# Full-height PE transposes for the sample-token tile of the attention probabilities and of the reciprocal rows, with a GpSimd zero fill of the spare probability rows

A Trainium2 kernel in raw Bass, reviewed for correctness before it was run.

## The reference

~~~python
import jax, jax.numpy as jnp
from jax import lax
import numpy as np
D_MODEL = 1024
BATCH = 1
SEQ = 512
DEPTH = 1
DEC_BATCH = 1
DEC_SEQ = 64
PAST_LEN = 256
CHUNK = 64
Q_BLOCK = 128
N_MEM = 256
FOX_HEADS = 8
FOX_HEAD_DIM = 64
FOX_WIDTH = FOX_HEADS * FOX_HEAD_DIM
MLA_HEADS = 8
MLA_NOPE_DIM = 64
MLA_ROPE_DIM = 32
MLA_V_DIM = 64
MLA_WIDTH = MLA_HEADS * MLA_V_DIM
MLA_Q_RANK = 384
MLA_KV_RANK = 256
MIX_WIDTH = FOX_WIDTH + MLA_WIDTH
MEM_HEADS = 4
MEM_HEAD_DIM = 128
MEM_WIDTH = MEM_HEADS * MEM_HEAD_DIM
D_FF = -(-8 * D_MODEL // (3 * 256)) * 256
ROPE_THETA = 10000.0
RMS_EPS = 1e-6
FORGET_BIAS_INIT = 3.0
FOX_SCALE = FOX_HEAD_DIM ** -0.5
MLA_SCALE = (MLA_NOPE_DIM + MLA_ROPE_DIM) ** -0.5
MEM_SCALE = MEM_HEAD_DIM ** -0.5
IN_SPLITS = (FOX_WIDTH, FOX_WIDTH, FOX_WIDTH, FOX_HEADS, MLA_Q_RANK, MLA_KV_RANK, MLA_ROPE_DIM)
IN_WIDTH = 3 * FOX_WIDTH + FOX_HEADS + MLA_Q_RANK + MLA_KV_RANK + MLA_ROPE_DIM
kernel_name = "hybrid_fox_mla_streaming_step"
def rms_norm(x, g):
    xf = x.astype(jnp.float32)
    y = xf * lax.rsqrt(jnp.mean(xf * xf, axis=-1, keepdims=True) + RMS_EPS)
    return (y * g.astype(jnp.float32)).astype(x.dtype)
def rope_tables(pos):
    half = MLA_ROPE_DIM // 2
    inv = ROPE_THETA ** (-jnp.arange(half, dtype=jnp.float32) / half)
    ang = pos.astype(jnp.float32)[:, None] * inv[None, :]
    return jnp.cos(ang), jnp.sin(ang)
def apply_rope(x, cos, sin):
    xf = x.astype(jnp.float32)
    x1, x2 = jnp.split(xf, 2, axis=-1)
    return jnp.concatenate([x1 * cos - x2 * sin, x2 * cos + x1 * sin], axis=-1).astype(x.dtype)
def attend(q, k, v, q_pos, k_pos, scale, unit, q_bias=None, k_bias=None):
    s = jnp.einsum("bqhd,bkhd->bhqk", q, k).astype(jnp.float32) * scale
    if q_bias is not None:
        s = s + jnp.swapaxes(q_bias, 1, 2)[..., :, None] - jnp.swapaxes(k_bias, 1, 2)[..., None, :]
    visible = (k_pos[None, :] // unit) <= (q_pos[:, None] // unit)
    s = jnp.where(visible, s, -jnp.inf)
    p = jax.nn.softmax(s, axis=-1).astype(v.dtype)
    return jnp.einsum("bhqk,bkhd->bqhd", p, v)
def attend_blocks(q, k, v, q_pos, k_pos, scale, unit, q_bias=None, k_bias=None):
    B, T, H, dk = q.shape
    nb = T // Q_BLOCK
    qb = jnp.swapaxes(q.reshape(B, nb, Q_BLOCK, H, dk), 0, 1)
    pb = q_pos.reshape(nb, Q_BLOCK)
    if q_bias is None:
        out = lax.map(lambda a: attend(a[0], k, v, a[1], k_pos, scale, unit), (qb, pb))
    else:
        bb = jnp.swapaxes(q_bias.reshape(B, nb, Q_BLOCK, H), 0, 1)
        out = lax.map(lambda a: attend(a[0], k, v, a[1], k_pos, scale, unit, a[2], k_bias), (qb, pb, bb))
    return jnp.swapaxes(out, 0, 1).reshape(B, T, H, v.shape[-1])
def project_mixers(h, pos, w_in, b_f, g_cq, w_uq, g_ckv):
    B, T, _ = h.shape
    z = h @ w_in
    offs = np.cumsum(IN_SPLITS)[:-1].tolist()
    q_f, k_f, v_f, f_logit, c_q, c_kv, k_r = jnp.split(z, offs, axis=-1)
    fox_q = q_f.reshape(B, T, FOX_HEADS, FOX_HEAD_DIM)
    fox_k = k_f.reshape(B, T, FOX_HEADS, FOX_HEAD_DIM)
    fox_v = v_f.reshape(B, T, FOX_HEADS, FOX_HEAD_DIM)
    logf = jax.nn.log_sigmoid((f_logit + b_f).astype(jnp.float32))
    cos, sin = rope_tables(pos)
    q_m = (rms_norm(c_q, g_cq) @ w_uq).reshape(B, T, MLA_HEADS, MLA_NOPE_DIM + MLA_ROPE_DIM)
    q_nope, q_rope = jnp.split(q_m, [MLA_NOPE_DIM], axis=-1)
    mla_q = jnp.concatenate([q_nope, apply_rope(q_rope, cos[:, None, :], sin[:, None, :])], axis=-1)
    ckv = rms_norm(c_kv, g_ckv)
    kr = apply_rope(k_r, cos, sin)
    return fox_q, fox_k, fox_v, logf, mla_q, ckv, kr
def mla_keys_values(ckv, kr, w_ukv):
    B, S, _ = ckv.shape
    kv = (ckv @ w_ukv).reshape(B, S, MLA_HEADS, MLA_NOPE_DIM + MLA_V_DIM)
    k_nope, v = jnp.split(kv, [MLA_NOPE_DIM], axis=-1)
    k = jnp.concatenate([k_nope, jnp.broadcast_to(kr[:, :, None, :], (B, S, MLA_HEADS, MLA_ROPE_DIM))], axis=-1)
    return k, v
def memory_kv(mem, g_mem_src, w_mk, w_mv):
    B, M, _ = mem.shape
    m = rms_norm(mem, g_mem_src)
    return ((m @ w_mk).reshape(B, M, MEM_HEADS, MEM_HEAD_DIM),
            (m @ w_mv).reshape(B, M, MEM_HEADS, MEM_HEAD_DIM))
def trunk_layer(x, pos, mem_k, mem_v, past, w):
    (g_mix, w_in, b_f, g_cq, w_uq, g_ckv, w_ukv, g_fox_out, g_mla_out, w_o,
     g_mem, w_mq, w_mo, g_ffn, w_gate, w_up, w_down) = w
    B, T, _ = x.shape
    h = rms_norm(x, g_mix)
    fox_q, fox_k, fox_v, logf, mla_q, ckv, kr = project_mixers(h, pos, w_in, b_f, g_cq, w_uq, g_ckv)
    if past is None:
        cum = jnp.cumsum(logf, axis=1)
        fox_o = attend_blocks(fox_q, fox_k, fox_v, pos, pos, FOX_SCALE, 1, cum, cum)
        mk, mv = mla_keys_values(ckv, kr, w_ukv)
        mla_o = attend_blocks(mla_q, mk, mv, pos, pos, MLA_SCALE, CHUNK)
    else:
        c_fk, c_fv, c_lf, c_ckv, c_kr = past
        P = c_fk.shape[1]
        k_pos = jnp.arange(P + T, dtype=jnp.int32)
        cum = jnp.cumsum(jnp.concatenate([c_lf.astype(jnp.float32), logf], axis=1), axis=1)
        fox_o = attend(fox_q, jnp.concatenate([c_fk, fox_k], axis=1), jnp.concatenate([c_fv, fox_v], axis=1),
                       pos, k_pos, FOX_SCALE, 1, cum[:, P:], cum)
        mk, mv = mla_keys_values(jnp.concatenate([c_ckv, ckv], axis=1), jnp.concatenate([c_kr, kr], axis=1), w_ukv)
        mla_o = attend(mla_q, mk, mv, pos, k_pos, MLA_SCALE, CHUNK)
    mixed = jnp.concatenate([rms_norm(fox_o.reshape(B, T, FOX_WIDTH), g_fox_out),
                             rms_norm(mla_o.reshape(B, T, MLA_WIDTH), g_mla_out)], axis=-1)
    x = x + mixed @ w_o
    q = (rms_norm(x, g_mem) @ w_mq).reshape(B, T, MEM_HEADS, MEM_HEAD_DIM)
    s = jnp.einsum("bqhd,bmhd->bhqm", q, mem_k).astype(jnp.float32) * MEM_SCALE
    p = jax.nn.softmax(s, axis=-1).astype(mem_v.dtype)
    o = jnp.einsum("bhqm,bmhd->bqhd", p, mem_v).reshape(B, T, MEM_WIDTH)
    x = x + o @ w_mo
    hf = rms_norm(x, g_ffn)
    x = x + (jax.nn.silu(hf @ w_gate) * (hf @ w_up)) @ w_down
    return x, (fox_k, fox_v, logf, ckv, kr)
def setup_inputs(seed: int = 0) -> dict:
    key = jax.random.key(seed)
    ks = iter(jax.random.split(key, 40))
    f32 = jnp.float32
    def nrm(shape, scale=1.0):
        return jax.random.normal(next(ks), shape, f32) * scale
    def gain(n):
        return 1.0 + nrm((DEPTH, n), 0.02)
    L = DEPTH
    return {
        "x_prompt": nrm((BATCH, SEQ, D_MODEL)),
        "x_sample": nrm((DEC_BATCH, DEC_SEQ, D_MODEL)),
        "mem_prompt": nrm((BATCH, N_MEM, D_MODEL)),
        "cache_fox_k": nrm((L, DEC_BATCH, PAST_LEN, FOX_HEADS, FOX_HEAD_DIM)),
        "cache_fox_v": nrm((L, DEC_BATCH, PAST_LEN, FOX_HEADS, FOX_HEAD_DIM)),
        "cache_fox_logf": jax.nn.log_sigmoid(FORGET_BIAS_INIT + nrm((L, DEC_BATCH, PAST_LEN, FOX_HEADS))),
        "cache_mla_ckv": nrm((L, DEC_BATCH, PAST_LEN, MLA_KV_RANK)),
        "cache_mla_kr": nrm((L, DEC_BATCH, PAST_LEN, MLA_ROPE_DIM)),
        "cache_mem_k": nrm((L, DEC_BATCH, N_MEM, MEM_HEADS, MEM_HEAD_DIM)),
        "cache_mem_v": nrm((L, DEC_BATCH, N_MEM, MEM_HEADS, MEM_HEAD_DIM)),
        "g_mix": gain(D_MODEL),
        "w_in": nrm((L, D_MODEL, IN_WIDTH), D_MODEL ** -0.5),
        "b_f": FORGET_BIAS_INIT + nrm((L, FOX_HEADS), 0.1),
        "g_cq": gain(MLA_Q_RANK),
        "w_uq": nrm((L, MLA_Q_RANK, MLA_HEADS * (MLA_NOPE_DIM + MLA_ROPE_DIM)), MLA_Q_RANK ** -0.5),
        "g_ckv": gain(MLA_KV_RANK),
        "w_ukv": nrm((L, MLA_KV_RANK, MLA_HEADS * (MLA_NOPE_DIM + MLA_V_DIM)), MLA_KV_RANK ** -0.5),
        "g_fox_out": gain(FOX_WIDTH),
        "g_mla_out": gain(MLA_WIDTH),
        "w_o": nrm((L, MIX_WIDTH, D_MODEL), MIX_WIDTH ** -0.5),
        "g_mem_src": gain(D_MODEL),
        "w_mk": nrm((L, D_MODEL, MEM_WIDTH), D_MODEL ** -0.5),
        "w_mv": nrm((L, D_MODEL, MEM_WIDTH), D_MODEL ** -0.5),
        "g_mem": gain(D_MODEL),
        "w_mq": nrm((L, D_MODEL, MEM_WIDTH), D_MODEL ** -0.5),
        "w_mo": nrm((L, MEM_WIDTH, D_MODEL), MEM_WIDTH ** -0.5),
        "g_ffn": gain(D_MODEL),
        "w_gate": nrm((L, D_MODEL, D_FF), D_MODEL ** -0.5),
        "w_up": nrm((L, D_MODEL, D_FF), D_MODEL ** -0.5),
        "w_down": nrm((L, D_FF, D_MODEL), D_FF ** -0.5),
        "g_final": 1.0 + nrm((D_MODEL,), 0.02),
    }
def reference(x_prompt, x_sample, mem_prompt, cache_fox_k, cache_fox_v, cache_fox_logf,
              cache_mla_ckv, cache_mla_kr, cache_mem_k, cache_mem_v,
              g_mix, w_in, b_f, g_cq, w_uq, g_ckv, w_ukv, g_fox_out, g_mla_out, w_o,
              g_mem_src, w_mk, w_mv, g_mem, w_mq, w_mo, g_ffn, w_gate, w_up, w_down, g_final):
    t_p = x_prompt.shape[1]
    t_s = x_sample.shape[1]
    past_len = cache_fox_k.shape[2]
    pos_p = jnp.arange(t_p, dtype=jnp.int32)
    pos_s = past_len + jnp.arange(t_s, dtype=jnp.int32)
    xp, xs = x_prompt, x_sample
    rows_p, rows_s, mem_p = [], [], []
    for l in range(DEPTH):
        w = (g_mix[l], w_in[l], b_f[l], g_cq[l], w_uq[l], g_ckv[l], w_ukv[l], g_fox_out[l], g_mla_out[l], w_o[l],
             g_mem[l], w_mq[l], w_mo[l], g_ffn[l], w_gate[l], w_up[l], w_down[l])
        mk_p, mv_p = memory_kv(mem_prompt, g_mem_src[l], w_mk[l], w_mv[l])
        xp, rp = trunk_layer(xp, pos_p, mk_p, mv_p, None, w)
        past = (cache_fox_k[l], cache_fox_v[l], cache_fox_logf[l], cache_mla_ckv[l], cache_mla_kr[l])
        xs, rs = trunk_layer(xs, pos_s, cache_mem_k[l], cache_mem_v[l], past, w)
        rows_p.append(rp)
        rows_s.append(rs)
        mem_p.append((mk_p, mv_p))
    y_prompt = rms_norm(xp, g_final)
    y_sample = rms_norm(xs, g_final)
    p_fox_k = jnp.stack([r[0] for r in rows_p])
    p_fox_v = jnp.stack([r[1] for r in rows_p])
    p_fox_logf = jnp.stack([r[2] for r in rows_p])
    p_mla_ckv = jnp.stack([r[3] for r in rows_p])
    p_mla_kr = jnp.stack([r[4] for r in rows_p])
    p_mem_k = jnp.stack([m[0] for m in mem_p])
    p_mem_v = jnp.stack([m[1] for m in mem_p])
    s_fox_k = jnp.stack([r[0] for r in rows_s])
    s_fox_v = jnp.stack([r[1] for r in rows_s])
    s_fox_logf = jnp.stack([r[2] for r in rows_s])
    s_mla_ckv = jnp.stack([r[3] for r in rows_s])
    s_mla_kr = jnp.stack([r[4] for r in rows_s])
    return (y_prompt, y_sample, p_fox_k, p_fox_v, p_fox_logf, p_mla_ckv, p_mla_kr, p_mem_k, p_mem_v,
            s_fox_k, s_fox_v, s_fox_logf, s_mla_ckv, s_mla_kr)
_drawn_inputs = setup_inputs
def setup_inputs(seed=0):
    import zlib
    import numpy as np
    out = dict(_drawn_inputs(seed))
    spreads = {}
    factors = {'g_cq': 5.288,
     'g_ckv': 3.034,
     'g_fox_out': 5.478,
     'g_mla_out': 5.395,
     'g_mem_src': 2.948,
     'g_mem': 8.0,
     'g_ffn': 5.029,
     'g_final': 7.551,
     'cache_mla_ckv': 8.0,
     'cache_mla_kr': 4.365}
    for name, (base, spread) in spreads.items():
        noise = np.random.default_rng([zlib.crc32(name.encode()), seed]).standard_normal(out[name].shape)
        drawn = base * np.exp(spread * noise) if base else spread * noise
        out[name] = __import__('jax').numpy.asarray(drawn.astype(out[name].dtype))
    for name, factor in factors.items():
        out[name] = (out[name] * factor).astype(out[name].dtype)
    return out
~~~

## The kernel before

This version passed the check below.

Parts that the change does not touch are left out, as marked.

~~~python
from contextlib import ExitStack
import numpy as np
import concourse.bass as bass
from concourse import mybir
F32 = mybir.dt.float32
F32R = mybir.dt.float32r
BF16 = mybir.dt.bfloat16
ALU = mybir.AluOpType
ACT = mybir.ActivationFunctionType
AX = mybir.AxisListType.X
D = 1024
TP, TS = 512, 64
T = TP + TS
HT = T // 2
PAST = 256
NK = TP + PAST + TS
HK = NK // 2
H, HD = 8, 64
QR, KVR, RD = 384, 256, 32
NM, MH, MD = 256, 4, 128
FF = 2816
KT = D // 128
FT = FF // 128
TT = 5
WB = 1024
FOX_SCALE = HD ** -0.5
MLA_SCALE = (HD + RD) ** -0.5
MEM_SCALE = MD ** -0.5
EPS = 1e-6
BIG = 3.0e38
MASKED = -1.0e30
B_G, B_CQ2, B_CKV, B_V, B_QK = 0, 4, 5, 7, 11
B_UQ = (19, 21, 22, 24)
B_KV = (20, 23)
B_WOF, B_MK, B_WOM, B_MV, B_MQ = (25, 26, 28, 30), (27, 29, 31, 33), (32, 34, 36, 38), (35, 37, 39, 41), (40, 42, 43, 44)
B_MO = 45
B_FRONT = 49
BLOCK_COLS = [768 if b < 4 or b in B_UQ else 1024 for b in range(B_FRONT)]
BLOCK_AT = [sum(BLOCK_COLS[:b]) for b in range(B_FRONT + 1)]
DOWN_K = (8, 8, 6)
TICKS = 80
LAST = 96
QK_AT = (1, 3, 5, 7, 10, 12, 15, 17, 20, 22)
UQ_AT = (25, 34, 36, 46, 50, 56, 64, 70)
KP_AT = (30, 40, 54, 60)
V_AT = ((27, 32, 33, 42, 43, 44, 45), (52, 53, 58, 59, 62, 63, 66))
RB_AT = (23, 28, 38, 48, 68, 74, 78, 86)
FC_AT = 67
FR_AT = 72
WO_AT = (76, 80, 82, 84, 88, 90, 92, 94)
CHUNKS = sorted([t + k for t in UQ_AT + KP_AT + RB_AT + WO_AT + (FR_AT,) for k in (0, 1)]
# ... lines 52 to 55 left out
FILLER_END = {14: QK_AT[1], 15: QK_AT[3], 16: QK_AT[5], 17: QK_AT[7], 18: QK_AT[9], 19: UQ_AT[1] + 1, 20: V_AT[0][6], 21: UQ_AT[3] + 1, 22: UQ_AT[5] + 1, 23: V_AT[1][6],
              24: UQ_AT[7] + 1, 25: WO_AT[1] + 1, 26: WO_AT[3] + 1, 28: WO_AT[5] + 1, 30: WO_AT[7] + 1}
G_MIX, G_CQ, G_CKV, G_OUT, G_MEM, G_FFN, G_FIN, G_SRC, G_BF = 0, 8, 11, 13, 21, 29, 37, 45, 53
C_GAIN, C_ID, C_TABQ, C_TABK, C_MASK = 0, 64, 192, 192 + T, 192 + 2 * T
C_END = C_MASK + 256
S_EPS, S_RCM, S_RC2, S_T10, S_F10, S_NMAX, S_SUM, S_RI, S_COL, S_RCC, S_MCOL, S_MRC = (
    0, 1, 6, 11, 21, 31, 36, (56, 80), 66, 71, 76, 78)
S_LSD, S_LRC = S_SUM, S_SUM + 10
def tok(tt):
    return 128 if tt < 4 else TS
def build(nc, i_, o_, cum_dram):
    end = nc.sbuf_usable_end
# ... lines 68 to 74 left out
    wlo, c = place("wlo", [128, 3, WB], F32R, c)
    ident, c = place("ident", [128, 128], F32, c)
    identb, c = place("identb", [128, 128], BF16, c)
    maskb, c = place("maskb", [128, 2, 128], BF16, c)
# ... lines 79 to 98 left out
    tabk, _ = place("tabk", [128, T], F32, c)
    rb, c = place("rb", [128, TT, 2, 64], F32, c)
    krf, c2 = place("krf", [128, NK], F32, c)
    osum, _ = place("osum", [64, T], F32, c)
# ... lines 103 to 111 left out
    pt = (pt0, pt1)
    probs, c2 = place("probs", [128, 1664], F32, xbase + 14848)
    assert c2 <= xbase + 21504
    xb, _ = place("xb", [128, KT, T], F32, xbase)
# ... lines 116 to 187 left out
    with ExitStack() as ctx:
        ps = ctx.enter_context(nc.psum_tensor("ps", [128, 8, 512], F32))
        flat = ps[:, :, :].rearrange("p a b -> p (a b)")
        def sem(name):
            return ctx.enter_context(nc.semaphore(name))
# ... lines 193 to 213 left out
        s_gain, s_c1, s_cv, s_clf = sem("s_gain"), sem("s_c1"), sem("s_cv"), sem("s_clf")
        s_init, s_mask, s_zero = sem("s_init"), sem("s_mask"), sem("s_zero")
        s_hhi, s_hlo, s_sq, s_acc = sem("s_hhi"), sem("s_hlo"), sem("s_sq"), sem("s_acc")
        s_gdone, s_cqhi, s_cqlo, s_cqsq, s_cqacc = (sem("s_gdone"), sem("s_cqhi"), sem("s_cqlo"), sem("s_cqsq"),
# ... lines 218 to 226 left out
        s_kvlo, s_kvst = sem("s_kvlo"), sem("s_kvst")
        s_vev, s_vhi, s_vst = sem("s_vev"), sem("s_vhi"), sem("s_vst")
        s_qkev, s_pk = sem("s_qkev"), sem("s_pk")
        x_qhi, x_khi, x_qlo, x_klo = sem("x_qhi"), sem("x_khi"), sem("x_qlo"), sem("x_klo")
# ... lines 231 to 256 left out
        fox_k = i_["fox_k"].rearrange("p (k n) -> p k n", k=4)
        C1 = [(ident[:, :], i_["consts"][:, C_ID:C_ID + 128]),
              (mstage[:, :, :], i_["consts"][:, C_MASK:C_END].rearrange("p (a b) -> p a b", a=2)),
              (tabk[64:128, :], i_["consts"][64:128, C_TABK:C_TABK + T]),
# ... lines 261 to 265 left out
        PAIR_QK = (3, 0, 1, 2, 3, 0, 1, 2)
        PAIR_WOM = (3, 0, 1, 3, 0, 1, 3, 0)
        PAIR_MQ = (3, 0, 2, 2)
        PAIR_MO = (2, 1, 0, 3, 2, 1, 0, 3)
        P_AT = (0, 128, 384, 768, 1280)
# ... lines 271 to 283 left out
        T_OF = {0: 2, 1: 3, 2: 1, 3: 4}
        t_hi = [th[0][:, :, :], th[1][:, :, :], th[2][:, :, :], hhi[:, 0:4, x_high]]
        t_lo = [tl[0][:, :, :], tl[1][:, :, :], tl[2][:, :, :], hlo[:, 0:4, x_high]]
        W_X = [(t[:, 0:4, x_low], l[:, 0:4, x_low]) for t, l in ((hhi, hlo),)] + [(hhi[:, 4:8, x_low], hlo[:, 4:8, x_low])] \
            + [(t_hi[n], t_lo[n]) for n in range(4)] + [(hhi[:, 4:8, x_high], hlo[:, 4:8, x_high])]
        W_T = {2: 17, 3: 18, 4: 19, 5: 20}
        NW = FT - 2
        DOWN = [(m, c) for c in range(3) for m in range(2)] + [(m, c) for m in range(2, KT) for c in range(3)]
        DOWN_W = [128 * DOWN_K[c] for m, c in DOWN]
        V_S, V_G1, V_U2, V_U3, V_L2, V_L3, V_UH, V_U4, V_L4, V_U1, V_G2, V_GR, V_L6, V_HID = 1, 5, 6, 7, 8, 9, 10, 11, 12, 13, 14, 15, 16, 17
        V_OVER = {V_G1: 1, V_U2: 2, V_U3: 3, V_UH: 4, V_U4: 5, V_U1: 6, V_G2: 7, V_GR: 8, V_HID: 9}
        V_0, V_N = 8, 17
        V_LAST = V_0 + V_N * (NW - 1)
        W_FREE = {1: V_G2, 2: V_U2, 3: V_U3, 4: V_U4, 5: V_U1}
        W_SUM = {2: 1, 3: 3, 4: 0, 6: 2}
        W_LOW = {2: V_L2, 3: V_L3, 4: V_L4, 6: V_L6}
        W_POOL = {0: 1, 1: 2, 5: 3}
        W_BANK = (0, 1, 2, 3, 4, 5, 1)
# ... lines 302 to 332 left out
        def cols(u):
            return 128 * (u + 1) if u < 4 else PAST + TS
        def blocks(u):
            return u + 1 if u < 4 else 3
        def prob(u, w):
            return probs[0:tok(u), P_AT[u]:P_AT[u] + w]
        def kept(t, u):
            if u == 4:
                return t[:, 13 * 128:13 * 128 + 192].rearrange("p (b q) -> p b q", q=TS)
            n = u + 1
            at, skip = (128, 256) if u == 3 else (128 * u, 0)
            return t[:, at:at + 384 * n].rearrange("p (b q) -> p b q", q=384)[:, :, skip:skip + 128]
        def turned(s):
            u = s % 5
            return ps[:, 2 + s % 2, 0:blocks(u) * 128].rearrange("p (b q) -> p b q", q=128)[:, :, 0:tok(u)]
        def mkept(t, u):
            if u == 4:
                return t[:, 1024:1152].rearrange("p (b q) -> p b q", q=TS)
            return t[:, 0:1024].rearrange("p (b q) -> p b q", q=512)[:, :, 128 * u:128 * u + 128]
        def mturned(s):
            return ps[:, s % 2, 0:256].rearrange("p (b q) -> p b q", q=128)[:, :, 0:tok(s % 5)]
        def out_of(j):
            return fo[:, j, :] if j < 4 else olof[:, j, :]
# ... lines 356 to 359 left out
        def keys_of(t, half):
            return t[:, HK * half:HK * half + HK]
        @block.tensor
        def _(pe):
            def product(out, l, r, start, stop):
                (lh, ll), (rh, rl) = l, r
                nc.tensor.matmul(out, lh, rh, start=start, stop=False)
                nc.tensor.matmul(out, ll, rh, start=False, stop=False)
                return nc.tensor.matmul(out, lh, rl, start=False, stop=stop)
            def wide(pair, kn, w, x, first=True, last=True, k0=0, wait_k=None):
                for k in range(kn):
# ... lines 371 to 377 left out
            def columns(bank, source, tiles=TT, at=0):
                for tt in range(tiles):
                    mm = nc.tensor.matmul(ps[:, bank, at + tt:at + tt + 1], source[:, 128 * tt:128 * tt + 128], ones[:, 0:1],
                                          start=True, stop=True)
                return mm
            def spread(out, col, tiles):
                for tt in tiles:
                    n, at = tok(tt), 128 * (tt - tiles[0])
                    mm = nc.tensor.transpose(out[:, at:at + n], col[0:n, tt:tt + 1].to_broadcast([n, 128]), ident[0:n, 0:n])
                return mm
            x1 = (hhi, hlo)
# ... lines 389 to 427 left out
            for c in range(4):
                b = B_V + c
                pe.wait_ge(f_lo, b + 1)
                for kk in range(2):
                    k = 2 * c + kk
                    for tt in range(TT):
                        a, n = 128 * tt, tok(tt)
                        mm = product(ps[0:n, tt, :], [t[:, k, a:a + n] for t in x1],
                                     [front(b, lo, 2, 512)[:, kk, :] for lo in (0, 1)], k == 0, k == 7)
# ... lines 437 to 444 left out
                    pe.wait_ge(s_kvev, 2)
                    pe.wait_ge(s_kvsq, 2)
                    spread(rows2(6), small[:, S_F10:S_F10 + 5], range(TT)).then_inc(s_lrow, 1)
                elif c == 2:
                    pe.wait_ge(s_lat, 4)
                    spread(rows2(6), small[:, S_F10 + 5:S_F10 + 10], range(TT)).then_inc(s_lrow, 1)
            for i in range(3):
                if i == 0:
                    pe.wait_ge(s_kvn, 2)
                else:
                    pe.wait_ge(s_vev, (2, 4)[i - 1])
                full(B_QK + i, PAIR_QK[i])
            def scores(s):
                c, u = s // 5, s % 5
                if u == 0 and c < H:
                    pe.wait_ge(x_qlo, c + 1)
                    pe.wait_ge(x_klo, c + 1)
                    pe.wait_ge(x_qdup, c + 1)
                    pe.wait_ge(x_kdup, c + 1)
                    pe.wait_ge(s_bias[c % 2], 32 if c < 4 else 48 if c < 6 else 64)
                elif u == 0 and c >= H:
                    m = c - H
                    pe.wait_ge(s_uqlo, m + 1)
                    pe.wait_ge(s_fev, nth(KP_AT[m // 2] + 1) + 1)
                    if m < 4:
                        pe.wait_ge(s_krc, 2 * m + 2)
                if s < 2:
                    pe.wait_ge(s_mask, 1)
                    pe.wait_ge(s_qkev, 2)
                else:
                    pe.wait_ge(s_ex, s - 1)
                n, w = tok(u), cols(u)
                r = c % 4
                out = ps[0:n, s % 2, 0:w]
                q = slice(128 * u, 128 * u + n)
                ks = slice(0, w) if u < 4 else slice(TP, NK)
                masked = c < H or u < 4
                if c < H:
                    nc.tensor.matmul(out, q1[r][:, q], k1[r][:, ks], start=True, stop=False)
                    nc.tensor.matmul(out, q2[r][:, q], k2[r][:, ks], start=False, stop=False)
                else:
                    mm = product(out, (q1[r][:, q], q2[r][:, q]), (k1[r][:, ks], k2[r][:, ks]), True, not masked)
                if masked:
                    new = slice(w - n, w) if u < 4 else slice(0, TS)
                    mm = nc.tensor.matmul(out[:, new], identb[:, 0:n], maskb[:, 0 if c < H else 1, 0:n],
                                          start=False, stop=True)
                mm.then_inc(s_qk, 1)
            def turn(s):
                u = s % 5
                n = tok(u)
                pe.wait_ge(s_ex, s + 1)
                if s < 2:
                    pe.wait_ge(s_qkev, 3)
                elif s % 2 == 0:
                    pe.wait_ge(s_pta, s // 2)
                else:
                    pe.wait_ge(s_ptv, s // 2)
                for kb in range(blocks(u)):
                    mm = nc.tensor.transpose(ps[:, 2 + s % 2, 128 * kb:128 * kb + n],
                                             probs[0:n, P_AT[u] + 128 * kb:P_AT[u] + 128 * kb + 128], ident[0:n, 0:n])
                mm.then_inc(s_tr, 1)
            def values(p):
                g, h = p // 2 % 2, 2 * p % 4
                pe.wait_ge(s_pta, 5 * p + 5)
                pe.wait_ge(s_ptv, 5 * p + 4)
                if p == 0:
                    pe.wait_ge(s_vhi, 7)
                    pe.wait_ge(s_vev, 5)
                else:
                    pe.wait_ge(s_o, p)
                if 2 * p >= H:
                    pe.wait_ge(s_fev, nth(V_AT[(2 * p - H) // 4][6]) + 1)
                for kb in range(4):
                    for e in range(2):
                        mm = nc.tensor.matmul(ps[64 * e:64 * e + 64, 4, 128 * kb:512], va[:, g, kb, h + e, :],
                                              pt[e][:, 512 * kb:512 * kb + 512 - 128 * kb], start=kb == 0, stop=kb == 3)
                    if kb == 0:
                        mm.then_inc(s_pv0, 1)
                mm.then_inc(s_pvp, 1)
            def sample_values(p):
                g, h = p // 2 % 2, 2 * p % 4
                pe.wait_ge(s_ptv, 5 * p + 5)
                for kb in range(3):
                    at = 13 * 128 + TS * kb
                    for e in range(2):
                        mm = nc.tensor.matmul(ps[64 * e:64 * e + 64, 5, 0:TS], va[:, g, 4 + kb, h + e, :], pt[e][:, at:at + TS],
                                              start=kb == 0, stop=kb == 2)
                mm.then_inc(s_pv, 1)
            def filler_bank(n):
                if n < 2:
                    pe.wait_ge(s_qkev, 1)
                else:
                    pe.wait_ge(s_fev, n - 1)
                return 6 + n % 2
            def head_part(i, bank, k0):
                b, half = B_QK + 3 + i // 2, i % 2
                c = slice(half * HT, half * HT + HT)
                for k in range(k0, k0 + 4):
                    mm = product(ps[:, bank, 0:HT], [front(b, lo, KT, 128)[:, k, :] for lo in (0, 1)],
                                 [t[:, k, c] for t in x1], k == 0, k == 7)
                return mm
            def filler(s):
                if s + 1 in QK_AT:
                    i = QK_AT.index(s + 1)
                    bank = filler_bank(nth(s + 1))
                    pe.wait_ge(f_lo, B_QK + 3 + i // 2 + 1)
                    head_part(i, bank, 0)
                if s not in CHUNKS:
                    return
                n = nth(s)
                if s in QK_AT:
                    head_part(QK_AT.index(s), 6 + n % 2, 4).then_inc(s_fdone, 1)
                    return
                bank = filler_bank(n)
                for h, at in enumerate(UQ_AT):
                    if s in (at, at + 1):
                        half, b = s - at, B_UQ[h // 2]
                        if half == 0:
                            pe.wait_ge(f_lo, b + 1)
                        c = slice(half * HT, half * HT + HT)
                        for k in range(3):
                            mm = product(ps[:, bank, 0:HT], [front(b, lo, 6, 128)[:, 3 * (h % 2) + k, :] for lo in (0, 1)],
                                         [t[:, k, c] for t in (cqhi, cqlo)], k == 0, k == 2)
                for p, at in enumerate(KP_AT):
                    if s in (at, at + 1):
                        half, b, a = s - at, B_KV[p // 2], 128 * (p % 2)
                        pe.wait_ge(f_lo, b + 1)
                        pe.wait_ge(s_kvlo, 2)
                        for k in range(2):
                            mm = product(ps[:, bank, 0:HK], [front(b, lo, 2, 512)[:, k, a:a + 128] for lo in (0, 1)],
                                         [keys_of(t[:, k, :], half) for t in (ckvhi, ckvlo)], k == 0, k == 1)
                for g, ats in enumerate(V_AT):
                    if s in ats:
                        b, t_ = B_KV[g], ats.index(s)
                        pe.wait_ge(f_lo, b + 1)
                        rows = 128 if t_ < 6 else TS
                        for k in range(2):
                            mm = product(ps[0:rows, bank, 0:256],
                                         [t[:, k, 128 * t_:128 * t_ + rows] for t in (ckvhi, ckvlo)],
                                         [front(b, lo, 2, 512)[:, k, 256:512] for lo in (0, 1)], k == 0, k == 1)
                for p, at in enumerate(RB_AT):
                    if s == at:
                        pe.wait_ge(s_rb, p + 1)
                        for tt in range(4):
                            mm = nc.tensor.transpose(ps[:, bank, 128 * tt:128 * tt + 128],
                                                     rb[:, tt, :, :].rearrange("p a b -> p (a b)"), ident[:, :])
                    elif s == at + 1:
                        mm = nc.tensor.transpose(ps[:, bank, 0:TS], rb[0:TS, 4, :, :].rearrange("p a b -> p (a b)"),
                                                 ident[0:TS, 0:TS])
                if s == FC_AT:
                    pe.wait_ge(s_oacc, 3)
                    mm = columns(bank, sqacc)
                if s == FR_AT:
                    pe.wait_ge(s_frc, 1)
                    mm = spread(ps[:, bank, :], small[:, S_RCC:S_RCC + 5], range(4))
                if s == FR_AT + 1:
                    mm = spread(ps[:, bank, :], small[:, S_RCC:S_RCC + 5], range(4, 5))
                for m, at in enumerate(WO_AT):
                    if s in (at, at + 1):
                        half, b = s - at, B_WOF[m // 2]
                        pe.wait_ge(f_lo, b + 1)
                        pe.wait_ge(s_olo, 4)
                        c = slice(half * HT, half * HT + HT)
                        for k in range(4):
                            mm = product(ps[:, bank, 0:HT], [front(b, lo, 8, 128)[:, 4 * (m % 2) + k, :] for lo in (0, 1)],
                                         [t[:, k, c] for t in x1], k == 0, k == 3)
                mm.then_inc(s_fdone, 1)
            def memory_keys(m):
                b = B_MK[m]
                pe.wait_ge(f_lo, b + 1)
                for k in range(KT):
                    mm = product(ps[:, m, 0:NM], [front(b, lo, KT, 128)[:, k, :] for lo in (0, 1)],
                                 [t[:, k, :] for t in (memh, meml)], k == 0, k == KT - 1)
                mm.then_inc(f_used[b % 3], 1)
            for s in range(LAST):
                if s < TICKS:
                    scores(s)
                if 12 <= s <= 82 and s % 10 == 2:
                    values(s // 10 - 1)
                if 12 <= s <= 83 and s % 10 == 3:
                    sample_values(s // 10 - 1)
                filler(s)
                if 2 <= s < TICKS + 2:
                    turn(s - 2)
                if s == 85:
                    pe.wait_ge(s_mmlo, 8)
                    pe.wait_ge(s_ex, TICKS)
                    memory_keys(0)
                elif s == 87:
                    pe.wait_ge(s_mmacc, 3)
                    pe.wait_ge(s_o, H)
                    columns(4, msq[:, 0, :], 2).then_inc(n_col, 1)
                elif s == 90:
                    pe.wait_ge(n_rc, 2)
                    spread(ps[:, 5, :], small[:, S_MRC:S_MRC + 2], range(2)).then_inc(n_row, 1)
                elif s == 91:
                    memory_keys(1)
                elif s == 93:
# ... lines 643 to 705 left out
            def mscores(s):
                h, u = s // 5, s % 5
                n = tok(u)
                if u == 0:
                    pe.wait_ge(s_mqlo, h + 1)
# ... lines 711 to 719 left out
            def mturn(s):
                u = s % 5
                n = tok(u)
                pe.wait_ge(m_sc, s + 1)
                if s < 2:
# ... lines 725 to 727 left out
                else:
                    pe.wait_ge(m_ptv, s // 2)
                for kb in range(2):
                    mm = nc.tensor.transpose(ps[:, s % 2, 128 * kb:128 * kb + n], mprobs[0:n, u, 128 * kb:128 * kb + 128],
                                             ident[0:n, 0:n])
                mm.then_inc(m_tr, 1)
            def mvalues(h):
# ... lines 735 to 742 left out
                e = slice(128 * h, 128 * h + 128)
                for kb in range(2):
                    mm = nc.tensor.matmul(ps[:, 6, :], vmf[:, kb, e], mpt[:, 512 * kb:512 * kb + 512],
                                          start=kb == 0, stop=kb == 1)
                mm.then_inc(m_pv0, 1)
                for kb in range(2):
                    at = 1024 + TS * kb
                    mm = nc.tensor.matmul(ps[:, 7, 0:TS], vmf[:, 2 + kb, e], mpt[:, at:at + TS],
                                          start=kb == 0, stop=kb == 1)
                mm.then_inc(m_pv, 1)
            QUERY_AT = {0: (2, 0, 1), 1: (2, 1, 2), 2: (2, 2, 3), 3: (2, 3, 4), 4: (2, 4, 5), 5: (2, 5, 6), 6: (2, 6, 8),
# ... lines 754 to 861 left out
            def last_columns(half):
                pe.wait_ge(r_acc, 14 + 8 + half)
                for n in range(3):
                    at = half * HT + 96 * n
                    mm = nc.tensor.matmul(ps[0:96, 4 + half, n:n + 1], sqacc[:, at:at + 96], ones[:, 0:1], start=True, stop=True)
                mm.then_inc(n_col, 1)
            def last_rows(half):
                pe.wait_ge(n_rc, 6 + half)
                for n in range(3):
                    at = S_LRC + 3 * half + n
                    mm = nc.tensor.transpose(ps[:, half, 96 * n:96 * n + 96], small[0:96, at:at + 1].to_broadcast([96, 128]),
                                             ident[0:96, 0:96])
                mm.then_inc(n_row, 1)
            pe.wait_ge(r_x, 16 + KT - 2)
# ... lines 876 to 896 left out
        def _(act):
# ... lines 898 to 999 left out
            def expo(s):
                c, u = s // 5, s % 5
                n, w = tok(u), cols(u)
                act.wait_ge(s_mx, s + 1)
                need(act, s_tr, s - 4)
# ... lines 1005 to 1010 left out
            def turned_act(s):
                c, u = s // 5, s % 5
                act.wait_ge(s_tr, s + 1)
                if s == 0:
                    act.wait_ge(s_vhi, 7)
                    act.wait_ge(s_vst, 32)
                if c >= 2:
                    act.wait_ge(s_pv0 if u == 0 else s_pv if u == 4 else s_pvp, c // 2)
# ... lines 1019 to 1036 left out
            HIGH_AT = (26, 31, 41, 51, 71, 77, 81, 89)
            QUERY_HI_AT = {9: 4, 10: 5, 19: 6, 20: 7}
            KEY_HI_AT = {5: 2, 6: 3, 14: 4, 15: 5, 24: 6, 25: 7}
            SPLIT_AT = {4: 17, 8: 18, 13: 19, 18: 20, 23: 21, 36: 22, 46: 23, 48: 24, 59: 25, 67: 26, 72: 27, 82: 28, 86: 29,
# ... lines 1041 to 1134 left out
            for s in range(5 * MH + 5):
# ... lines 1136 to 1142 left out
                if s < 5 * MH:
                    n = tok(u)
                    act.wait_ge(m_mx, s + 1)
                    need(act, m_tr, s - 4)
# ... lines 1147 to 1255 left out
            G_END = 4 + 7 * NW
# ... lines 1257 to 1307 left out
        def _(dve):
# ... lines 1309 to 1314 left out
            v.memset(sq2[:, T:TT * 128], 1.0)
            v.memset(probs[0:TS, P_AT[4] + 320:P_AT[4] + 384], 0.0)
            v.memset(small[:, S_EPS:S_EPS + 1], EPS).then_inc(s_init, 1)
            def add_square(j):
# ... lines 1319 to 1352 left out
            v.tensor_copy(maskb[:, :, :], mstage[:, :, :])
            v.tensor_copy(identb[:, :], ident[:, :]).then_inc(s_mask, 1)
            cq_low(2, 3)
            cq_add(2)
# ... lines 1357 to 1399 left out
            dve.wait_ge(s_ncum, 1)
            v.tensor_tensor_scan(ncum[:, TP:T], one.to_broadcast([8, TS]), lfk[:, TP:T], ncum[:, NK - 1:NK],
                                 ALU.mult, ALU.subtract).then_inc(s_ncum, 1)
            dve.wait_ge(s_ncum, 3)
# ... lines 1404 to 1418 left out
            for tt in range(TT):
                n = tok(tt)
                v.tensor_scalar(vst[0:n, tt, :], ps[0:n, tt, :], small[0:n, S_RCM + tt:S_RCM + tt + 1], None, ALU.mult)\
                    .then_inc(s_vev, 1)
# ... lines 1423 to 1454 left out
            def maxima(s):
                c, u = s // 5, s % 5
                n, w = tok(u), cols(u)
                dve.wait_ge(s_qk, s + 1)
                need(dve, s_ex, s - 4)
                nmax = small[0:n, S_NMAX + u:S_NMAX + u + 1]
                v.tensor_reduce(nmax, ps[0:n, s % 2, 0:w], AX, ALU.max, negate=True).then_inc(s_mx, 1)
            def turned_dve(s):
                c, u = s // 5, s % 5
                dve.wait_ge(s_tr, s + 1)
                if s == 1:
                    dve.wait_ge(s_vhi, 7)
                    dve.wait_ge(s_vst, 32)
                if c >= 2:
                    dve.wait_ge(s_pv0 if u == 0 else s_pv if u == 4 else s_pvp, c // 2)
# ... lines 1470 to 1473 left out
            def evicted(s):
# ... lines 1475 to 1506 left out
                for g, ats in enumerate(V_AT):
                    if s in ats:
                        t = ats.index(s)
                        rows = 128 if t < 6 else TS
                        dve.wait_ge(s_pv, 2 * g + 2)
                        v.tensor_copy(va[0:rows, g, t, :, :], ps[0:rows, bank, 0:256].rearrange("p (h e) -> p h e", h=4))\
# ... lines 1513 to 1538 left out
            LOW_AT = (27, 32, 42, 52, 72, 78, 82, 90)
            QUERY_DUP_AT = {9: 4, 10: 5, 19: 6, 20: 7}
            KEY_DUP_AT = {5: 2, 6: 3, 14: 4, 15: 5, 24: 6, 25: 7}
# ... lines 1542 to 1636 left out
            for s in range(5 * MH + 6):
                h, u = s // 5, s % 5
                if s < 5 * MH:
                    n = tok(u)
                    dve.wait_ge(m_qk, s + 1)
                    need(dve, m_ex, s - 4)
# ... lines 1643 to 1654 left out
                if 1 <= s < 5 * MH + 1:
                    t = s - 1
                    h, u = t // 5, t % 5
                    n = tok(u)
                    at, to = S_SUM + 10 * (h % 2) + 2 * u, S_COL + 5 * (h % 2) + u
                    dve.wait_ge(m_ex, t + 1)
# ... lines 1661 to 1840 left out
            residual(KT - 1, KT - 1, x_low, ps[:, 6, 0:HT], lambda a: a)
            squares(KT - 1, x_low)
            reciprocals(0)
            outputs(0, range(4))
            dve.wait_ge(g_used, 4 + 7 * NW + 3 * KT)
            residual(KT - 1, KT, x_high, ps[:, 7, 0:HT], lambda a: a)
            outputs(0, range(4, 6))
            squares(KT, x_high)
            outputs(0, range(6, 8))
            reciprocals(1)
            outputs(1, range(8))
        @block.gpsimd
        def _(pool):
            g = nc.gpsimd
            def rest(b):
                n = BLOCK_COLS[b]
                pool.wait_ge(f_hi, b + 1)
                g.tensor_tensor(wlo[:, b % 3, 0:n], wraw[:, b % 2, 0:n], f(whi[:, b % 3, 0:n]), ALU.subtract).then_inc(f_lo, 1)
            pool.wait_ge(f_hi, 1)
            g.tensor_tensor(wlo[:, 0, 384:768], wraw[:, 0, 384:768], f(whi[:, 0, 384:768]), ALU.subtract).then_inc(f_lo, 1)
            for b in range(1, 11):
                rest(b)
                if 3 <= b < 7:
                    r = b - 3
                    pool.wait_ge(f_lo, b + 1)
                    g.memset(f(q2[r][half_b(r), :]), 1.0).then_inc(s_zero, 1)
                    pool.wait_ge(s_zero, 2 * r + 1)
                    g.memset(f(k2[r][half_b(r), :]), 0.0).then_inc(s_zero, 1)
                    pool.wait_ge(s_zero, 2 * r + 2)
            rest(11)
            for j in range(2):
                pool.wait_ge(s_kvhi, j + 1)
                pool.wait_ge(s_kvst, 16)
                g.tensor_tensor(ckvlo[:, j, :], ckvf[:, j, :], f(ckvhi[:, j, :]), ALU.subtract).then_inc(s_kvlo, 1)
                rest(12 + j)
            def query_lo(c):
                a = half_a(c)
                if c in (0, 2, 4, 6):
                    pool.wait_ge(f_lo, {0: 14, 2: 16, 4: 19, 6: 21}[c])
                pool.wait_ge(x_qhi, c + 1)
                g.tensor_tensor(q1[c % 4][half_b(c), :], qt[a, :], f(q1[c % 4][a, :]), ALU.subtract).then_inc(x_qlo, 1)
                pool.wait_ge(x_qlo, c + 1)
            def key_lo(c):
                a = half_a(c)
                if c in (0, 2, 4, 6):
                    pool.wait_ge(f_lo, {0: 15, 2: 18, 4: 20, 6: 22}[c])
                pool.wait_ge(x_khi, c + 1)
                g.tensor_tensor(k2[c % 4][a, :], kt[a, :], f(k1[c % 4][a, :]), ALU.subtract).then_inc(x_klo, 1)
                pool.wait_ge(x_klo, c + 1)
            for p in range(2):
                query_lo(2 * p)
                query_lo(2 * p + 1)
                rest(14 + 2 * p)
                if p == 0:
                    key_lo(0)
                    key_lo(1)
                    rest(15)
            REST_AT = {4: 17, 8: 18, 13: 19, 18: 20, 23: 21, 36: 22, 46: 23, 48: 24, 59: 25, 67: 26, 72: 27, 82: 28, 86: 29,
                       87: 30, 92: 31, 93: 32}
            HIGH_AT = (26, 31, 41, 51, 71, 77, 81, 89)
            QUERY_LO_AT = {9: 4, 10: 5, 19: 6, 20: 7}
            KEY_LO_AT = {5: 2, 6: 3, 14: 4, 15: 5, 24: 6, 25: 7}
            RB_BUILD = (12, 26, 31, 41, 51, 70, 76, 82)
            KR_AT = (27, 32, 37, 42)
            for s in range(LAST + 1):
                if s in RB_BUILD:
                    p = RB_BUILD.index(s)
                    pool.wait_ge(s_ri, p + 1)
                    if p > 0:
                        pool.wait_ge(s_fdone, nth(RB_AT[p - 1] + 1) + 1)
                    g.tensor_copy(rb[:, :, :, :], small[:, S_RI[p % 2]:S_RI[p % 2] + 10].rearrange("p (u h) -> p u h", h=2)
                                  .unsqueeze(3).to_broadcast([128, TT, 2, 64])).then_inc(s_rb, 1)
                if s in QUERY_LO_AT:
                    query_lo(QUERY_LO_AT[s])
                if s in KEY_LO_AT:
                    key_lo(KEY_LO_AT[s])
                if s in REST_AT:
                    rest(REST_AT[s])
                for h, at in enumerate(UQ_AT):
                    if s == at + 3:
                        pool.wait_ge(s_uqhi, h + 1)
                        g.tensor_tensor(q2[h % 4][:, :], qf[h % 4][:, :], f(q1[h % 4][:, :]), ALU.subtract).then_inc(s_uqlo, 1)
                if s in KR_AT:
                    r = KR_AT.index(s)
                    if r == 0:
                        pool.wait_ge(s_kr, 4)
                    pool.wait_ge(s_qk, 5 * r + 25)
                    if r == 2:
                        pool.wait_ge(s_uqlo, 2)
                    else:
                        pool.wait_ge(s_rb, {0: 2, 1: 3, 3: 4}[r])
                    g.tensor_copy(k1[r][64:128, :], krf[64:128, :]).then_inc(s_krc, 1)
                    pool.wait_ge(s_krc, 2 * r + 1)
                    g.tensor_tensor(k2[r][64:128, :], krf[64:128, :], f(k1[r][64:128, :]), ALU.subtract).then_inc(s_krc, 1)
                    pool.wait_ge(s_krc, 2 * r + 2)
                if s - 1 in HIGH_AT and s not in (HIGH_AT[0] + 1, HIGH_AT[4] + 1):
                    j = HIGH_AT.index(s - 1)
                    pool.wait_ge(s_osq, j + 1)
                    need(pool, s_oacc, j - 1 if j < 4 else j - 2)
# ... lines 1940 to 1998 left out
        def _(sp):
# ... lines 2000 to 2047 left out
            sp.wait_ge(s_vev, TT)
            sp.dma_start(o_["fox_v"].rearrange("p (k n) -> p k n", k=TT)[:, 0:4, :], vst[:, 0:4, :]).then_inc(s_vst, 16)
            sp.dma_start(o_["fox_v"].rearrange("p (k n) -> p k n", k=TT)[0:TS, 4, :], vst[0:TS, 4, :]).then_inc(s_vst, 16)
            load(14)
            sp.wait_ge(s_cumd, 16)
            sp.wait_ge(s_zero, 8)
            def gate_sums(c):
                at = half_b(c).start
# ... lines 2056 to 2155 left out
            sp.wait_ge(s_kvst, 16)
            sp.wait_ge(s_vst, 32)
            for p in range(4):
                sp.wait_ge(s_kst[p], 16)
# ... lines 2160 to 2163 left out
def constants():
# ... lines 2165 to 2170 left out
    inv = np.float32(10000.0) ** (-np.arange(half, dtype=np.float32) / np.float32(half))
    pos = np.concatenate([np.arange(TP), PAST + np.arange(TS)]).astype(np.float32)
    ang = pos[:, None] * inv[None, :]
    cos, sin = np.cos(ang).astype(np.float32), np.sin(ang).astype(np.float32)
# ... lines 2175 to 2217 left out
def answers(get):
    def tokens(a, k):
        return np.ascontiguousarray(a.reshape(128, k, T).transpose(2, 1, 0).reshape(T, k * 128))
    def split(a, *tail):
        return a[0:TP].reshape((1, 1, TP) + tail), a[TP:T].reshape((1, 1, TS) + tail)
    y = tokens(get("y"), KT)
    pk, sk = split(tokens(get("fox_k"), 4), H, HD)
# ... lines 2225 to 2230 left out
    mv = get("mem_v").reshape(128, 2, 512).transpose(1, 0, 2).reshape(1, 1, NM, MH, MD)
    return (y[0:TP].reshape(1, TP, D), y[TP:T].reshape(1, TS, D), pk, pv, pf, pc, pr, mk, mv, sk, sv, sf, sc, sr)
def layout(x_prompt, x_sample, mem_prompt, cache_fox_k, cache_fox_v, cache_fox_logf, cache_mla_ckv, cache_mla_kr,
           cache_mem_k, cache_mem_v, g_mix, w_in, b_f, g_cq, w_uq, g_ckv, w_ukv, g_fox_out, g_mla_out, w_o,
# ... lines 2235 to 2242 left out
    c[0:H, G_BF] = np.asarray(b_f).reshape(-1)
    x = np.concatenate([flat2(x_prompt, TP), flat2(x_sample, TS)], 0)
    fv = flat2(cache_fox_v, PAST)
    v3 = np.zeros((384, 512), np.float32)
# ... lines 2247 to 2261 left out
OUTS = dict(y=(128, KT * T), fox_k=(128, 4 * T), fox_v=(128, TT * 512), logf=(H, T), ckv=(128, 2 * T), kr=(RD, T),
            mem_k=(128, MH * NM), mem_v=(128, 2 * 512))
def kernel(x_prompt, x_sample, mem_prompt, cache_fox_k, cache_fox_v, cache_fox_logf, cache_mla_ckv, cache_mla_kr,
# ... lines 2265 to 2272 left out
    i_ = {k: nc.dram_tensor(k, a.shape, F32, kind="ExternalInput").ap() for k, a in ins.items()}
    o_ = {k: nc.dram_tensor("out_" + k, shape, F32, kind="ExternalOutput").ap() for k, shape in OUTS.items()}
    cum = nc.dram_tensor("gate_sums", (H, 3, NK), F32, kind="Internal").ap()
# ... lines 2276 to 2279 left out
~~~

## The change

The sample tile holds 64 tokens, so its transposes used a 64-row slice and a 64×64 corner of the identity, unlike every other tile. The change gives the transposes in `turn` and in the `rb` piece one shape, 128×128 against the full `ident`. GpSimd zeroes rows 64–127 of the sample columns of `probs` once and signals it on `s_zero`, and TensorE waits for that before its first sample turn. The last `rb` tile needs no fill of its own, because `rb` is already built on all 128 partitions.

~~~diff
--- before.py
+++ after.py
@@ -490,19 +490,20 @@
                                           start=False, stop=True)
                 mm.then_inc(s_qk, 1)
             def turn(s):
                 u = s % 5
-                n = tok(u)
                 pe.wait_ge(s_ex, s + 1)
+                if s == 4:
+                    pe.wait_ge(s_zero, 9)
                 if s < 2:
                     pe.wait_ge(s_qkev, 3)
                 elif s % 2 == 0:
                     pe.wait_ge(s_pta, s // 2)
                 else:
                     pe.wait_ge(s_ptv, s // 2)
                 for kb in range(blocks(u)):
-                    mm = nc.tensor.transpose(ps[:, 2 + s % 2, 128 * kb:128 * kb + n],
-                                             probs[0:n, P_AT[u] + 128 * kb:P_AT[u] + 128 * kb + 128], ident[0:n, 0:n])
+                    mm = nc.tensor.transpose(ps[:, 2 + s % 2, 128 * kb:128 * kb + 128],
+                                             probs[:, P_AT[u] + 128 * kb:P_AT[u] + 128 * kb + 128], ident[:, :])
                 mm.then_inc(s_tr, 1)
             def values(p):
                 g, h = p // 2 % 2, 2 * p % 4
                 pe.wait_ge(s_pta, 5 * p + 5)
@@ -588,10 +589,9 @@
                         for tt in range(4):
                             mm = nc.tensor.transpose(ps[:, bank, 128 * tt:128 * tt + 128],
                                                      rb[:, tt, :, :].rearrange("p a b -> p (a b)"), ident[:, :])
                     elif s == at + 1:
-                        mm = nc.tensor.transpose(ps[:, bank, 0:TS], rb[0:TS, 4, :, :].rearrange("p a b -> p (a b)"),
-                                                 ident[0:TS, 0:TS])
+                        mm = nc.tensor.transpose(ps[:, bank, 0:128], rb[:, 4, :, :].rearrange("p a b -> p (a b)"), ident[:, :])
                 if s == FC_AT:
                     pe.wait_ge(s_oacc, 3)
                     mm = columns(bank, sqacc)
                 if s == FR_AT:
@@ -1886,8 +1886,10 @@
                     pool.wait_ge(f_lo, {0: 15, 2: 18, 4: 20, 6: 22}[c])
                 pool.wait_ge(x_khi, c + 1)
                 g.tensor_tensor(k2[c % 4][a, :], kt[a, :], f(k1[c % 4][a, :]), ALU.subtract).then_inc(x_klo, 1)
                 pool.wait_ge(x_klo, c + 1)
+            pool.wait_ge(s_vst, 32)
+            g.memset(probs[TS:128, P_AT[4]:P_AT[4] + 384], 0.0).then_inc(s_zero, 1)
             for p in range(2):
                 query_lo(2 * p)
                 query_lo(2 * p + 1)
                 rest(14 + 2 * p)
~~~

## The check

The check is the build for the chip, then a run in the instruction-level simulator with its race detector on. The run must end, and the outputs must be finite and agree with the reference within bounds. The ways it can end:

A. it passes
B. a data race: two accesses to the same memory (SBUF, PSUM or DRAM) that nothing orders, a PSUM bank conflict among them
C. a semaphore race: a wait that different increments can meet, or an increment or clear that is not ordered with a wait and can change what the wait sees
D. deadlock or hang: instructions wait on each other for ever, whether the build finds the cycle, the simulator stops, or the run times out
E. NaN or inf turns up in an output or on the way
F. wrong values: finite, but they differ from the reference by more than the check allows
G. a read of memory that was never written or still holds another tile's data, or an access out of bounds
H. the build refuses the kernel: no space, an operand or instruction that the hardware rules do not allow, or a check of the builder such as low-precision accumulation
I. the chip stops the program with an error

## The review, before the run

**Coverage of the zero fill.** The sample turn now reads rows 64–127 of `probs` as well.
- For `u == 4`, `turn` reads `probs[:, 1280:1664]`, three blocks of 128 columns.
- Rows 0–63, columns 1280–1599 come from `expo`. Columns 1600–1663 come from the old `v.memset(probs[0:TS, P_AT[4] + 320:P_AT[4] + 384], 0.0)`.
- Rows 64–127, columns 1280–1663 come from the new memset. The rectangle is covered exactly.
- `expo` writes only `tok(4)` = 64 rows there, so the zeros survive all 16 heads.
- For `u < 4` the operands are unchanged, because `n` was already 128.

**Ordering of the zero fill.** The first reader is `turn(4)`, which waits for `s_zero` 9. Later sample turns follow it in TensorE program order.

**Semaphore counts.** The four-trip loop gives `s_zero` 2 × 4 = 8, and GpSimd itself waits for 8 before going on. The ninth increment therefore cannot stand in for an earlier one in `sp.wait_ge(s_zero, 8)`. `s_vst` gets two increments of 16 and the new waiter asks for 32, as the existing waiters do.

**Deadlock.**
- GpSimd now stops for `s_vst` before `query_lo(0)`, after `rest(13)`.
- The stores need `s_vev` 5, which needs the four V blocks and so `f_lo` up to 11. All of that precedes the new wait.
- On the SP queue the stores come before `load(14)`, so they do not wait on later GpSimd work.
- `scores(0)` needs `x_qlo`, which follows the memset in GpSimd order, so `turn(4)` cannot wait for ever.

**Earlier owners of the zeroed bytes.**
- `probs` starts at `xbase + 14848`, so the filled columns span `xbase + 19968` to `xbase + 21504`.
- `xb` is 8 × 576 × 4 = 18432 bytes from `xbase` and ends below that.
- The initial DVE memset in the same column range already has to survive from start-up, which limits what can be staged there.
- `s_vst` 32 implies that the DVE has finished the V evictions, and with them the earlier mask, latent and gate work in its program order.
- The existing writers of `pt` wait for both `s_vhi` and `s_vst`, while the new memset waits for `s_vst` alone. That matters only if V staging reaches these bytes. `expo(0)` to `expo(2)` write the lower `probs` columns before `turned_act(0)` takes its `s_vst` wait, so V staging appears to lie under `pt`. The placement lines are not visible, so some doubt stays.

**Reciprocal rows (least trust).**
- The transpose at `at + 1` now reads `rb[64:128, 4]`, and nothing new fills it.
- `rb` is written by a `tensor_copy` of `small[:, S_RI…+10]` on all 128 partitions, so the bytes are written.
- Their value rests on rows 64–127 of the sample columns of `S_SUM`, which the 64-row exponentials would not write. An initial memset of `small` must make them finite and non-zero.
- That memset is not in view. The earlier version already copied these rows through GpSimd and passed, and the code pads elsewhere for full-height work, as in `sq2[:, T:TT * 128]`.
- If those rows were NaN, that would be NaN on the way (E).
- The rebuild of `rb` waits for `s_fdone` of chunk `RB_AT[p-1] + 1`, so the wider read is still protected.

**PSUM.**
- A sample turn writes 384 columns of bank 2 or 3. `u == 3` already fills 512 there, and the `s_pta`/`s_ptv` waits are unchanged.
- The `rb` piece writes 128 columns of its own filler bank after `filler_bank`'s wait.
- Readers still take `0:tok(u)` columns, so the extra columns are ignored.

**Legality and numerics.** The operands are all fp32, 128×128, with matching identity. A GpSimd memset of SBUF from partition 64 is ordinary and touches no PSUM. The added rows land only in the extra columns that the readers ignore, so results do not change.

Chances: A 79, B 6, C 1, D 2, E 6, F 3, G 2, H 1, I 0.
Forecast: A.

## The result

The version failed with a data race.

~~~text
RaceCondition: Serialization hazard (Pool instruction with Q7 core 4 writing SBUF partitions 64-79 then Pool instruction with Q7 core 0 writing SBUF partitions 64-79): the earlier instruction is Pool instruction #29 and engine Pool is only synchronized with Pool instructions through #25 when the current instruction issues; two Q7 cores both reading, or both writing, the same 16 SBUF partitions at the same time can corrupt data and hang the Pool engine (seen on trn2 hardware). Make the Pool engine wait for the earlier instruction's completion before it issues the current one.
Earlier instruction:
I-8500 :  PL TensorTensor wait:S[f_hi]>=14 out=[dt.float32r@wlo_51_set+1024:[[3072, 128], [1, 1024]]] in=[dt.float32@wraw_49_set+1024:[[2048, 128], [1, 1024]], dt.float32@whi_50_set+1024:[[3072, 128], [1, 1024]]] op=AluOpType.subtract  update:S[f_lo]++1
Current instruction:
I-8502 :  PL Memset wait:S[s_vst]>=32 out=[dt.float32@probs_76_set+107776:[[1664, 64], [1, 384]]] mode=Const constant=0  update:S[s_zero]++1
~~~

## The repair

A later version passed the same check. Against the failing version:

~~~diff
--- before.py
+++ after.py
@@ -1861,18 +1861,24 @@
             for b in range(1, 11):
                 rest(b)
                 if 3 <= b < 7:
                     r = b - 3
                     pool.wait_ge(f_lo, b + 1)
                     g.memset(f(q2[r][half_b(r), :]), 1.0).then_inc(s_zero, 1)
                     pool.wait_ge(s_zero, 2 * r + 1)
                     g.memset(f(k2[r][half_b(r), :]), 0.0).then_inc(s_zero, 1)
                     pool.wait_ge(s_zero, 2 * r + 2)
+                if b == 7:
+                    pool.wait_ge(f_lo, b + 1)
+                    pool.wait_ge(s_sq, KT)
+                    pool.wait_ge(s_hlo, KT)
+                    g.memset(probs[TS:128, P_AT[4]:P_AT[4] + 384], 0.0).then_inc(s_zero, 1)
+                    pool.wait_ge(s_zero, 9)
             rest(11)
             for j in range(2):
                 pool.wait_ge(s_kvhi, j + 1)
                 pool.wait_ge(s_kvst, 16)
                 g.tensor_tensor(ckvlo[:, j, :], ckvf[:, j, :], f(ckvhi[:, j, :]), ALU.subtract).then_inc(s_kvlo, 1)
                 rest(12 + j)
             def query_lo(c):
                 a = half_a(c)
                 if c in (0, 2, 4, 6):
@@ -1881,20 +1887,18 @@
                 g.tensor_tensor(q1[c % 4][half_b(c), :], qt[a, :], f(q1[c % 4][a, :]), ALU.subtract).then_inc(x_qlo, 1)
                 pool.wait_ge(x_qlo, c + 1)
             def key_lo(c):
                 a = half_a(c)
                 if c in (0, 2, 4, 6):
                     pool.wait_ge(f_lo, {0: 15, 2: 18, 4: 20, 6: 22}[c])
                 pool.wait_ge(x_khi, c + 1)
                 g.tensor_tensor(k2[c % 4][a, :], kt[a, :], f(k1[c % 4][a, :]), ALU.subtract).then_inc(x_klo, 1)
                 pool.wait_ge(x_klo, c + 1)
-            pool.wait_ge(s_vst, 32)
-            g.memset(probs[TS:128, P_AT[4]:P_AT[4] + 384], 0.0).then_inc(s_zero, 1)
             for p in range(2):
                 query_lo(2 * p)
                 query_lo(2 * p + 1)
                 rest(14 + 2 * p)
                 if p == 0:
                     key_lo(0)
                     key_lo(1)
                     rest(15)
             REST_AT = {4: 17, 8: 18, 13: 19, 18: 20, 23: 21, 36: 22, 46: 23, 48: 24, 59: 25, 67: 26, 72: 27, 82: 28, 86: 29,
~~~

## Which parts matter

Each of these was run through the same check:

- only the part of the repair at lines 1870 to 1870 (from `rest(11)`) of the failing version: failed with a data race, as before
- only the part of the repair at lines 1890 to 1891 (from `pool.wait_ge(s_vst, 32)`) of the failing version: deadlocked ("DeadlockException: Deadlock detected! / simulate(): machine quiescent with 7 timeline(s) still parked — deadlock: /   core 0 I-5656: parked on SemWait { wait: SyncWait { sync_type: semaphore, id: 189, ant_name: Some("s_tr"), wait_mode: sem_ge_imm, wait_value: Some(5), wait_reg: None }, receive_overhead_ns: 8 }")

## Why

**The fault.** The inserted memset covers half the partitions and follows full-height GpSimd work whose completion nothing awaits before the memset issues:

`pool.wait_ge(s_vst, 32)`
`g.memset(probs[TS:128, P_AT[4]:P_AT[4] + 384], 0.0).then_inc(s_zero, 1)`

**The two instructions.** The earlier one waits for `f_hi` 14, so by `pool.wait_ge(f_hi, b + 1)` it is `rest(13)`. Its offsets agree: `b % 3` and `b % 2` are both 1, hence `+1024` in `wlo` and in `wraw`. It writes 128 partitions. The current one starts at 64 × 1664 + 1280 = 107776, partition 64 of `probs`, and covers 64 partitions.

**Why they clash.** Their bytes differ; the clash is over partitions and Q7 cores. In the full-height subtract, core 4 writes partitions 64–79. In the memset that starts at partition 64, the tool gives partitions 64–79 to core 0. The cores are evidently counted from an instruction's first partition. Core 0 can finish its share of `rest(13)`, partitions 0–15, and begin the memset while core 4 is still writing 64–79.

**Why the wait does not help.** `s_vst` 32 follows the V stores, and these need V blocks 7 to 10, hence `f_lo` 11. The completion of `rest(13)` is the fourteenth `f_lo` increment, which that chain does not include.

Counting engine instructions back from #29 gives the second `ckvlo` subtract, `rest(12)`, the first `ckvlo` subtract and `rest(11)` as #25. That fits "only synchronized with Pool instructions through #25". The wait behind that bound appears to be in lines left out.

The version before had no such gap. The next Pool instruction was in `query_lo(0)`, which first waits for `f_lo` 14, the completion of `rest(13)`. The memset was placed ahead of that wait.

**The repair.** It moves the memset into the `b == 7` trip.
- `pool.wait_ge(f_lo, b + 1)` waits for `rest(7)`. The four-trip memsets before it were already awaited through `s_zero`.
- `pool.wait_ge(s_zero, 9)` afterwards keeps the full-height `rest(8)` from overtaking the memset, the same clash in reverse.
- Removing the old two lines takes away the unfenced instance.

These waits stand on completion increments, so they cure the hazard and do more than quiet the checker.

`pool.wait_ge(s_sq, KT)` and `pool.wait_ge(s_hlo, KT)` wait on semaphores that no printed Pool instruction increments. They do not order the reported pair. They appear to replace `s_vst` in protecting earlier owners of the bytes, but the placement lines are left out.

**What the parts show.** Adding the fenced memset alone still races, since the old memset remains. Removing the old memset alone deadlocks. In code order TensorE comes to `turn(4)` and its `pe.wait_ge(s_zero, 9)`, but the only remaining increments in the printed code are the eight of the four-trip loop. `turn(4)` would give the fifth `s_tr` increment, so the printed waiter on `s_tr` 5 stays parked.

**Not settled.** A smaller repair might keep the memset in place, with `pool.wait_ge(f_lo, 14)` before it and `pool.wait_ge(s_zero, 9)` after it. Not run. `query_lo(0)` makes the same `f_lo` wait next, so the first of these adds no new dependency. Whether `s_vst` 32 was enough to protect the memory's earlier owners is not shown by this run.

## On a chip

It could do harm on a chip: the tool message says that two Q7 cores writing the same 16 partitions at once can corrupt data and hang the Pool engine, "seen on trn2 hardware". The Trainium skill's "GPSIMD Engine Reference" supports the overlap, stating that consecutive Pool instructions are no barrier between cores. Whether these two would meet in time on a real run is not shown.

## The review in hindsight

The forecast was A, with 6 for B, and the review missed the fault. It had the neighbour in hand: "GpSimd now stops for `s_vst` before `query_lo(0)`, after `rest(13)`." It used that only to look for a deadlock. For ordering it checked the memset's readers and the earlier owners of its bytes, never the Pool instruction in front of it. Its last paragraph says "A GpSimd memset of SBUF from partition 64 is ordinary and touches no PSUM", which holds as to legality, but no step asks whether GpSimd program order separates the memset from its neighbours.

The printed code argued against that. The half-height memsets on `q2` and `k2` are fenced on both sides, by `pool.wait_ge(f_lo, b + 1)` before and `s_zero` waits after. For even `c`, `query_lo` opens with `pool.wait_ge(f_lo, {0: 14, 2: 16, 4: 19, 6: 21}[c])`, a wait of GpSimd on its own earlier subtract. The new memset has neither fence.

Its place of least trust, the full-height read of `rb`, was sound: the repaired version keeps that line and passes. Its coverage arithmetic for the zero fill is not contradicted either.

## What to carry to other kernels

When a GpSimd instruction is inserted, compare its partition range with those of the earlier Pool instructions whose completion is not yet awaited, and with those of the ones that follow it. If an instruction starts at another partition, the same 16 partitions may fall to a different Q7 core, and program order does not separate them even when the tensors differ. Wait on the earlier instruction's completion semaphore, and let the next instruction with another mapping wait on the new one. Where neighbouring code makes an engine wait on its own increments, ask what those waits protect before placing anything ahead of them.
